# A change to a kernel

A Trainium2 kernel in Tile. Each change is traced through the code before it is run; then its result is given, and at the end why.

## The inputs

From the reference program:

~~~python
D_MODEL = 2048
BATCH = 1
SEQ = 256
DEPTH = 1
MEM_LEN = 256
G_CHUNK = 128
G_GROUPS = 8
G_GROUP_DIM = D_MODEL // 16
G_WIDTH = G_GROUPS * G_GROUP_DIM
M_HEADS = 4
M_QK_DIM = D_MODEL // 8
M_V_DIM = D_MODEL // 4
M_QK_WIDTH = M_HEADS * M_QK_DIM
M_V_WIDTH = M_HEADS * M_V_DIM
M_CHUNK = 64
M_CONV = 4
X_HEADS = 4
X_HEAD_DIM = D_MODEL // 8
X_WIDTH = X_HEADS * X_HEAD_DIM
N_BRANCH = 3
D_FF = ((-(-8 * D_MODEL // 3) + 255) // 256) * 256
ALPHA = (2 * DEPTH) ** 0.25
BETA = (8 * DEPTH) ** -0.25
IN_SPLITS = (G_WIDTH, G_WIDTH, 2 * M_QK_WIDTH, M_V_WIDTH, M_V_WIDTH,
             M_HEADS, M_HEADS, X_WIDTH, N_BRANCH * D_MODEL)
IN_WIDTH = sum(IN_SPLITS)
IN_OFFSETS = tuple(int(o) for o in np.cumsum(IN_SPLITS)[:-1])
F_GATE_OFFSET = sum(IN_SPLITS[:6])
LN_EPS = 1e-5
kernel_name = 'gmlp_mlstm_memxattn_deepnorm_hybrid'
_first_inputs = setup_inputs
_narrow_inputs = setup_inputs
~~~

The reference program's inputs, by name, type and shape:

~~~text
x: float32 [1, 256, 2048]
mem: float32 [1, 256, 2048]
mem_ln_g: float32 [2048]
mem_ln_b: float32 [2048]
w_in: float32 [1, 2048, 15368]
b_in: float32 [1, 15368]
g_ln_g: float32 [1, 1024]
g_ln_b: float32 [1, 1024]
g_ws: float32 [1, 8, 128, 128]
g_bs: float32 [1, 8, 128]
m_conv_w: float32 [1, 4, 2048]
m_conv_b: float32 [1, 2048]
m_norm_g: float32 [1, 2048]
x_w_kv: float32 [1, 2048, 2048]
w_pa: float32 [1, 1024, 2048]
w_pb: float32 [1, 2048, 2048]
w_pc: float32 [1, 1024, 2048]
w_out: float32 [1, 2048, 2048]
ln1_g: float32 [1, 2048]
ln1_b: float32 [1, 2048]
w_gu: float32 [1, 2048, 11264]
w_down: float32 [1, 5632, 2048]
ln2_g: float32 [1, 2048]
ln2_b: float32 [1, 2048]
~~~

## The kernel

This version passes the check below. Parts that the changes do not touch are left out, as marked.

~~~python
import math
from contextlib import ExitStack
import numpy as np
import concourse.bass as bass
import concourse.tile as tile
from concourse import mybir
from concourse.masks import make_identity
from concourse._compat import with_exitstack
F32 = mybir.dt.float32
F32R = mybir.dt.float32r
I32 = mybir.dt.int32
AF = mybir.ActivationFunctionType
ALU = mybir.AluOpType
AX = mybir.AxisListType
D = 2048
P = 128
NT = 2
T = 256
KT = D // P
DFF = 5632
NB = DFF // 512
H = 4
ALPHA = 2.0 ** 0.25
EPS = 1e-5
RAW_BUFS = 6
HL_BUFS = 4
SPLIT_AHEAD = 3
LOAD_AHEAD = 8
SIDE_NS = 1000
VERBOSE = False
W1, W2, W3 = 7, 9, 8
_PPN = [("cw0", 16), ("cw1", 16), ("cw2", 16), ("cw3", 16), ("cb", 16), ("bqk", 16), ("mg", 16), ("mb", 16),
        ("bqx", 8), ("bzu", 8), ("bzo", 16), ("mng", 16), ("bga", 16), ("bgb", 16), ("bgc", 16),
        ("g1", 16), ("b1", 16), ("g2", 16), ("b2", 16)]
PP, _o = {}, 0
for _n, _w in _PPN:
    PP[_n] = _o
    _o += _w
PP_N = _o
WAIT = "wait"
class Job:
    def __init__(self, form, src, act, n, evac, needs=None, bias=None, done=None, pre=None, fine=False):
        self.form = form
        self.src = src
        self.act = act
        self.n = n
        self.evac = evac
        self.needs = needs or {}
        self.pre = pre or {}
        self.bias = bias
        self.done = done
        self.ps = [None, None]
        self.pq = {}
        self.bc = None
        self.fine = fine
class Act:
    def __init__(self, parts, per):
        self.parts = parts
        self.per = per
    def sta(self, kt, hl, t):
        return self.parts[kt // self.per][:, kt % self.per, hl, t * P:(t + 1) * P]
    def both(self, kt):
        return self.parts[kt // self.per][:, kt % self.per].rearrange("p a b -> p (a b)")
    def hi(self, kt):
        return self.parts[kt // self.per][:, kt % self.per, 0, :]
    def one(self, kt, hl):
        return self.parts[kt // self.per][:, kt % self.per, hl, :]
    def pair(self, kt, hl):
        return self.parts[kt // self.per][:, kt % self.per:kt % self.per + 2, hl, :]
@with_exitstack
def layer_kernel(ctx: ExitStack, tc: tile.TileContext, xT_d, mem_d, memT_d, wi_d, wif_d, wkv_d,
                 wpa_d, wpb_d, wpc_d, wout_d, wgu_d, wdn_d, pp_d, bif_d, gws_d, gbs_d, bin_d, gln_d, out_d):
    nc = tc.nc
    ve, ac, te, gp, sy = nc.vector, nc.scalar, nc.tensor, nc.gpsimd, nc.sync
    ctx.enter_context(tc.manual_schedule())
    cst = ctx.enter_context(tc.tile_pool(name="cst", bufs=1))
    big = ctx.enter_context(tc.tile_pool(name="big", bufs=1))
    wp = ctx.enter_context(tc.tile_pool(name="wp", bufs=HL_BUFS))
    tmp = ctx.enter_context(tc.tile_pool(name="tmp", bufs=4))
    sm = ctx.enter_context(tc.tile_pool(name="sm", bufs=2))
    psA = ctx.enter_context(tc.tile_pool(name="psA", bufs=3, space=bass.MemoryType.PSUM))
    psT = ctx.enter_context(tc.tile_pool(name="psT", bufs=2, space=bass.MemoryType.PSUM))
    cnt = [0]
    def nm(s):
        cnt[0] += 1
        return f"{s}{cnt[0]}"
    def slot(tag, shape, dt=F32):
        return big.tile(shape, dt, tag=tag, name=nm(tag))
    def t2(shape=None, dt=F32):
        return tmp.tile(shape or [P, 512], dt, tag="t2", name=nm("t2"))
    def g4(shape=None):
        return tmp.tile(shape or [P, 4, T], F32, tag="g4", name=nm("g4"), bufs=2)
    def bc2():
        return tmp.tile([P, 512], F32, tag="bc", name=nm("bc"), bufs=2)
    def small(tag, shape, bufs=2, dt=F32):
        return sm.tile(shape, dt, tag=tag, name=nm(tag), bufs=bufs)
    def bank():
        return psT.tile([P, 512], F32, tag="tr", name=nm("tr"))
    def two(a):
        return a.rearrange("p (a b) -> p a b", a=2)
    def flat(a):
        return a.rearrange("p a b -> p (a b)")
    def both_kt(row):
        return row.unsqueeze(1).to_broadcast([P, 2, T])
    ident = cst.tile([P, P], F32, tag="ident", name="ident")
    upper = cst.tile([P, P], F32, tag="upper", name="upper")
    mskp = cst.tile([P, P], F32, tag="mskp", name="mskp")
    mskn = cst.tile([P, P], F32, tag="mskn", name="mskn")
    ones = cst.tile([P, P], F32, tag="ones", name="ones")
    oned = cst.tile([P, 2], F32, tag="oned", name="oned")
    epst = cst.tile([P, 1], F32, tag="epst", name="epst")
    pre = cst.tile([P, 1], F32, tag="pre", name="pre")
    pp = cst.tile([P, PP_N], F32, tag="pp", name="pp")
    def pv(name, i):
        o = PP[name] + i
        return pp[:, o:o + 1]
    def consts():
        make_identity(nc, ident)
        gp.memset(ones, 1.0)
        gp.memset(oned, 1.0 / D)
        gp.memset(epst, EPS)
        gp.affine_select(out=upper, in_=ones, pattern=[[1, P]], compare_op=ALU.is_ge,
                         fill=0.0, base=0, channel_multiplier=-1)
        gp.memset(mskp, 0.0)
        gp.affine_select(out=mskp, in_=mskp, pattern=[[1, P]], compare_op=ALU.is_ge,
                         fill=1.0e4, base=0, channel_multiplier=-1)
        gp.memset(mskn, 0.0)
        gp.affine_select(out=mskn, in_=mskn, pattern=[[-1, P]], compare_op=ALU.is_ge,
                         fill=-1.0e30, base=0, channel_multiplier=1)
    def rsqrt_ops(v):
        y = small("rsy", [P, NT], 3)
        q = small("rsq", [P, NT], 3)
        ve.tensor_scalar(v, v, EPS, None, ALU.add)
        ve.tensor_single_scalar(q.bitcast(I32), v.bitcast(I32), 1, ALU.arith_shift_right)
        ve.tensor_scalar(y.bitcast(I32), q.bitcast(I32), -1.0, float(0x5F3759DF), ALU.mult, ALU.add)
        ve.tensor_single_scalar(v, v, -0.5, ALU.mult)
        for _ in range(3):
            for t in range(NT):
                ve.scalar_tensor_tensor(q[:, t:t + 1], y[:, t:t + 1], y[:, t:t + 1], v[:, t:t + 1], ALU.mult, ALU.mult)
            for t in range(NT):
                ve.scalar_tensor_tensor(y[:, t:t + 1], q[:, t:t + 1], 1.5, y[:, t:t + 1], ALU.add, ALU.mult)
        return y
    def split_from(src, hi_ap, lo_ap):
        ac.activation(hi_ap, src, AF.Copy)
        ve.tensor_sub(lo_ap, src, hi_ap)
    def rows(cols):
        b = bank()
        for i, c in enumerate(cols):
            te.transpose(b[:, i * P:(i + 1) * P], c.to_broadcast([P, P]), ident)
        return b
    tasks = []
    class Task:
        def __init__(self, name, gen):
            self.name = name
            self.gen = gen
            self.free = name.startswith("conv")
    def add_task(name, gen):
        tasks.append(Task(name, gen))
    def run_side(budget):
        held = False
        for t in list(tasks):
            if not t.free:
                if held:
                    continue
                held = True
            while budget > 0:
                try:
# ... lines 168 to 176 left out
    def drain(name):
        for t in list(tasks):
            if t.name == name:
                n = sum(1 for _ in t.gen)
                tasks.remove(t)
                if n and VERBOSE:
                    print("forced", name, n)
    xraw = slot("s5", [P, KT, T])
    xT = Act([slot("s0", [P, 8, 2, T], F32R), slot("s1", [P, 8, 2, T], F32R)], 8)
    S = {}
    def task_mem():
        memr = slot("s2", [P, KT, T])
        st = small("st", [P, NT, 4, 6])
        mv = small("mv", [P, NT, 2])
        for t in range(NT):
            mn = slot("h0", [P, D])
            sy.dma_start(mn, mem_d[t * P:(t + 1) * P, :])
            for c in range(2):
# ... lines 195 to 211 left out
        yield WAIT
        rb = t2()
        ac.activation(rb, b, AF.Copy)
        memT = Act([slot("s3", [P, 8, 2, T], F32R), slot("s4", [P, 8, 2, T], F32R)], 8)
        S["memT"] = memT
        for k2 in range(8):
# ... lines 218 to 221 left out
            for kt in (2 * k2, 2 * k2 + 1):
                ac.activation(memT.one(kt, 0), memr[:, kt], AF.Identity, bias=pv("mb", kt), scale=pv("mg", kt))
                ve.tensor_scalar(memr[:, kt], memr[:, kt], pv("mg", kt), pv("mb", kt), ALU.mult, ALU.add)
            ve.tensor_sub(memT.pair(2 * k2, 1), a, memT.pair(2 * k2, 0))
            yield 1000
    def task_a():
        wT = tmp.tile([P, 8, P], F32, tag="g4", name=nm("wT"), bufs=2)
# ... lines 229 to 231 left out
        bsb = tmp.tile([P, 8, P], F32, tag="g4", name=nm("bsb"), bufs=2)
        sy.dma_start(bsb.rearrange("p a b -> p (a b)"), gbs_d.to_broadcast([P, 8 * P]))
        uT, v = S["uT"], S["v"]
        st = small("st", [P, NT, 4, 6])
        mv = small("mv", [P, NT, 2])
        for t in range(NT):
            for c in range(2):
                ve.bn_stats(st[:, t, c], v[:, t, c * 512:(c + 1) * 512])
            ve.bn_aggr(mv[:, t], st[:, t, 0:2])
            yield 1300
        var = small("var", [P, NT])
        ve.tensor_copy(var, mv[:, :, 1])
        rs = rsqrt_ops(var)
        yield 2500
        for c in range(2):
            lnb = []
            for r in range(2):
                bt = bc2()
                sy.dma_start(bt, gln_d[r:r + 1, c * 512:(c + 1) * 512].to_broadcast([P, 512]))
                lnb.append(bt)
            yield WAIT
            yield WAIT
            for t in range(NT):
                a = v[:, t, c * 512:(c + 1) * 512]
                ve.scalar_tensor_tensor(a, a, mv[:, t, 0:1], lnb[0], ALU.subtract, ALU.mult)
                ve.scalar_tensor_tensor(a, a, rs[:, t:t + 1], lnb[1], ALU.mult, ALU.add)
                yield 1200
        yaT = Act([slot("s6", [P, 8, 2, T], F32R)], 8)
        S["yaT"] = yaT
        for k2 in range(4):
            yield WAIT
            b = bank()
            for j in range(2):
                g = 2 * k2 + j
                for t in range(NT):
                    te.matmul(b[:, j * T + t * P:j * T + (t + 1) * P], v[:, t, g * P:(g + 1) * P], wT[:, g, :],
                              start=True, stop=True)
            yield WAIT
            y = t2()
            ve.tensor_tensor(y.rearrange("p (g t c) -> p g t c", g=2, t=NT),
                             b.rearrange("p (g t c) -> p g t c", g=2, t=NT),
                             bsb[:, 2 * k2:2 * k2 + 2].unsqueeze(2).to_broadcast([P, 2, NT, P]), ALU.add)
            ve.tensor_mul(two(y), two(y), uT[:, 2 * k2:2 * k2 + 2])
            split_from(two(y), yaT.pair(2 * k2, 0), yaT.pair(2 * k2, 1))
            yield 1800
    def task_c():
        kT, qT = S["kqT"][:, 0], S["kqT"][:, 1]
        vx = S["vx"]
        ycT = Act([slot("s3", [P, 8, 2, T], F32R)], 8)
        S["ycT"] = ycT
        for h in range(H):
            yield WAIT
            b = bank()
            for t in range(NT):
                for j in range(2):
                    te.matmul(b[:, t * T:(t + 1) * T], qT[:, 2 * h + j, t * P:(t + 1) * P],
                              kT[:, 2 * h + j, :], start=(j == 0), stop=(j == 1))
            yield WAIT
            b3 = b.rearrange("p (t m) -> p t m", t=NT)
            mx = small("mx", [P, NT])
            nb = small("nb", [P, NT])
            ssum = small("ss", [P, NT])
            ve.tensor_reduce(mx, b3, AX.X, ALU.max)
            ve.tensor_single_scalar(nb, mx, -1.0 / 16.0, ALU.mult)
            p = t2([P, NT, T])
            for t in range(NT):
                ac.activation(p[:, t], b3[:, t], AF.Exp, bias=nb[:, t:t + 1], scale=1.0 / 16.0,
                              accum_out=ssum[:, t:t + 1])
            yield 700
            rs = small("rsm", [P, NT])
            ve.reciprocal(rs, ssum)
            for t in range(NT):
                ve.tensor_single_scalar(p[:, t], p[:, t], rs[:, t:t + 1], ALU.mult)
            yield 600
            yield WAIT
            b = bank()
            for mt in range(NT):
                for t in range(NT):
                    te.transpose(b[:, mt * T + t * P:mt * T + (t + 1) * P], p[:, t, mt * P:(mt + 1) * P], ident)
            yield WAIT
            pT = t2([P, NT, T])
            ac.activation(flat(pT), b, AF.Copy)
            yield 0
            yield WAIT
            b = bank()
            for j in range(2):
                for mt in range(NT):
                    te.matmul(b[:, j * T:(j + 1) * T], vx[:, mt, h * T + j * P:h * T + (j + 1) * P],
                              pT[:, mt, :], start=(mt == 0), stop=(mt == 1))
            yield WAIT
            split_from(two(b), ycT.pair(2 * h, 0), ycT.pair(2 * h, 1))
            yield 600
    gM = cst.tile([P, NT, H], F32, tag="gM", name="gM")
    gR = cst.tile([P, 3, H], F32, tag="gR", name="gR")
    gE = cst.tile([P, NT, H], F32, tag="gE", name="gE")
    def task_gates():
        wf = tmp.tile([P, KT, 8], F32, tag="bc", name=nm("wf"), bufs=2)
        sy.dma_start(wf, wif_d)
        bf = slot("bf", [8, 1])
        sy.dma_start(bf, bif_d)
        yield WAIT
        wfs = tmp.tile([P, KT, 2, 8], F32R, tag="bc", name=nm("wfs"), bufs=2)
        ac.activation(wfs[:, :, 0, :], wf, AF.Copy)
        ve.tensor_sub(wfs[:, :, 1, :], wf, wfs[:, :, 0, :])
        yield 200
        yield WAIT
        b = bank()
        for kt in range(KT):
            te.matmul(b[0:8], wfs[:, kt, 0], xT.both(kt), start=(kt == 0), stop=False)
            te.matmul(b[0:8, 0:T], wfs[:, kt, 1], xT.hi(kt), start=False, stop=(kt == KT - 1))
            if kt % 8 == 7:
                yield WAIT
        zr = t2()[0:8, 0:T]
        ac.activation(zr, b[0:8, T:2 * T], AF.Identity, bias=bf)
        ve.tensor_add(zr, zr, b[0:8, 0:T])
# ... lines 347 to 351 left out
        yield WAIT
        z = slot("gz", [P, NT, 8])
        ve.tensor_copy(flat(z), b[:, 0:16])
        yield 200
        f = z[:, :, H:]
        e = slot("ge", [P, NT, H])
        s = slot("gs", [P, NT, H])
        q = slot("gq", [P, NT, H])
        a = slot("ga", [P, NT, H])
        ve.scalar_tensor_tensor(e, f, -1.0, f, ALU.mult, ALU.min)
        ac.activation(e, e, AF.Exp)
        yield WAIT
        ve.tensor_scalar(s, e, 2.0, None, ALU.add)
        ve.reciprocal(s, s)
        ve.tensor_mul(s, s, e)
        ve.tensor_mul(q, s, s)
        yield 800
        ve.tensor_scalar(a, q, 1.0 / 17.0, 1.0 / 15.0, ALU.mult, ALU.add)
        for k in (13, 11, 9, 7, 5, 3, 1):
            ve.tensor_mul(a, a, q)
            ve.tensor_scalar(a, a, 1.0 / k, None, ALU.add)
            yield 400
        ve.tensor_mul(a, a, s)
        ve.tensor_single_scalar(s, f, 0.0, ALU.min)
        lf = slot("glf", [P, NT, H])
        ve.scalar_tensor_tensor(lf, a, -2.0, s, ALU.mult, ALU.add)
        yield 600
        yield WAIT
        b = bank()
        lf2 = lf.rearrange("p t h -> p (t h)")
        te.matmul(b[:, 0:8], upper, lf2, start=True, stop=True)
        te.matmul(b[:, 8:16], ones, lf2, start=True, stop=True)
        yield WAIT
        bl = slot("gbl", [P, H])
        bc = slot("gbc", [P, NT, H])
        ve.tensor_copy(bl, b[:, 8:8 + H])
        ve.tensor_copy(bc, b[:, 0:8].rearrange("p (t h) -> p t h", t=NT))
        for t in range(NT):
            ve.tensor_sub(gR[:, t], z[:, t, 0:H], bc[:, t])
        ve.tensor_add(gR[:, 2], gR[:, 0], bl)
        yield 1000
        for t in range(3):
            yield WAIT
            b = rows([gR[:, t, h:h + 1] for h in range(H)])
            yield WAIT
            if t < 2:
                r = t2([P, H, P])
                ve.tensor_tensor(r, b.rearrange("p (h s) -> p h s", h=H),
                                 mskn.unsqueeze(1).to_broadcast([P, H, P]), ALU.add)
                ve.tensor_reduce(gM[:, t], r, AX.X, ALU.max)
                yield 1200
            else:
                m0 = slot("gm0", [P, H])
                ve.tensor_reduce(m0, b.rearrange("p (h s) -> p h s", h=H), AX.X, ALU.max)
                ve.tensor_tensor(gM[:, 1], gM[:, 1], m0, ALU.max)
                ve.tensor_tensor(gM[:, 1], gM[:, 1], bl, ALU.max)
                yield 800
        ve.tensor_single_scalar(gM[:, 0], gM[:, 0], 0.0, ALU.max)
        ve.tensor_add(gE, gM, bc)
        ac.activation(gE, gE, AF.Exp, scale=-1.0)
        yield 400
    def task_conv(h):
        zc, qk = S["zc", h], S["qk", h]
        for c in range(4):
            j = (2 * h + c) if c < 2 else (8 + 2 * h + c - 2)
            y = t2([P, T])
            ve.tensor_scalar(y, zc[:, c, 3:3 + T], pv("cw3", j), pv("cb", j), ALU.mult, ALU.add)
            for k in (2, 1, 0):
                ve.scalar_tensor_tensor(y, zc[:, c, k:k + T], pv(f"cw{k}", j), y, ALU.mult, ALU.add)
            yield 1250
            yield WAIT
            ac.activation(qk[:, c], y, AF.Silu)
    def task_mlstm(h):
        qk, vm, sg = S["qk", h], S["vm", h], S["sg", h]
        q, k = qk[:, 0:2], qk[:, 2:4]
        if h == 0:
            S["ybT"] = Act([slot("s2", [P, 8, 2, T], F32R), slot("s4", [P, 8, 2, T], F32R)], 8)
        ybT = S["ybT"]
        yield WAIT
        bm = rows([gM[:, t, h:h + 1] for t in range(NT)])
        bs = bank()
        for j in range(2):
            te.matmul(bs[:, 0:T], k[:, j, 0:P], q[:, j, :], start=(j == 0), stop=(j == 1))
        for j in range(2):
            te.matmul(bs[:, T:T + P], k[:, j, P:T], q[:, j, P:T], start=(j == 0), stop=(j == 1))
        yield WAIT
        e = t2()[:, 0:384]
        ve.scalar_tensor_tensor(e[:, 0:P], bm[:, 0:P], gR[:, 0, h:h + 1], mskp, ALU.subtract, ALU.max)
        ve.tensor_scalar(e[:, P:T], bm[:, P:T], gR[:, 2, h:h + 1], None, ALU.subtract)
        ve.scalar_tensor_tensor(e[:, T:384], bm[:, P:T], gR[:, 1, h:h + 1], mskp, ALU.subtract, ALU.max)
        ac.activation(e, e, AF.Exp, scale=-1.0)
        yield 700
        yield WAIT
        pT = t2()[:, 0:384]
        ve.scalar_tensor_tensor(pT, bs[:, 0:384], 1.0 / 16.0, e, ALU.mult, ALU.mult)
        yield 500
        yield WAIT
        bd = bank()
        te.matmul(bd[:, 0:2], pT[:, 0:P], ones[:, 0:2], start=True, stop=True)
        te.matmul(bd[:, 2:4], pT[:, P:T], ones[:, 0:2], start=True, stop=False)
        te.matmul(bd[:, 2:4], pT[:, T:384], ones[:, 0:2], start=False, stop=True)
        b0 = bank()
        te.matmul(b0, pT[:, 0:P], vm[:, 0], start=True, stop=True)
        yield WAIT
        dn = small("dn", [P, NT])
        ve.tensor_copy(dn, bd[:, 0:4].rearrange("p (t c) -> p t c", t=NT)[:, :, 0])
        ve.scalar_tensor_tensor(dn, dn, -1.0, dn, ALU.mult, ALU.max)
        ve.tensor_max(dn, dn, gE[:, :, h])
        rr = small("rr", [P, NT])
        ve.reciprocal(rr, dn)
        yield 600
        b1 = bank()
        te.matmul(b1, pT[:, P:T], vm[:, 0], start=True, stop=False)
        te.matmul(b1, pT[:, T:384], vm[:, 1], start=False, stop=True)
        st = small("st", [P, NT, 4, 6])
        mv = small("mv", [P, NT, 2])
        ve.bn_stats(st[:, 0, 0], b0)
        yield 600
        yield WAIT
        ve.bn_stats(st[:, 1, 0], b1)
        for t in range(NT):
            ve.bn_aggr(mv[:, t], st[:, t, 0:1])
        yield 800
        var = small("var", [P, NT])
        ve.tensor_mul(var, rr, rr)
        ve.tensor_mul(var, var, mv[:, :, 1])
        rs = rsqrt_ops(var)
        a = small("aa", [P, NT])
        na = small("na", [P, NT])
        ve.tensor_mul(a, rs, rr)
        ve.scalar_tensor_tensor(na, a, -1.0, mv[:, :, 0], ALU.mult, ALU.mult)
        yield 3000
        ys = []
        for t in range(NT):
            y = t2()
            ac.activation(y, (b0, b1)[t], AF.Identity, bias=na[:, t:t + 1], scale=a[:, t:t + 1])
            ys.append(y)
        for k2 in range(2):
# ... lines 490 to 495 left out
            yield WAIT
            w = t2()
            for j in range(2):
                c = 2 * k2 + j
                ve.scalar_tensor_tensor(w[:, j * T:(j + 1) * T], b[:, j * T:(j + 1) * T], pv("mng", 4 * h + c),
                                        sg[:, c], ALU.mult, ALU.mult)
            kt = 4 * h + 2 * k2
            split_from(two(w), ybT.pair(kt, 0), ybT.pair(kt, 1))
            yield 1300
    def comb(job, hf, out, bias=None):
        ps = job.ps[hf]
        if bias is None:
            ac.activation(out, ps[:, :, T:2 * T], AF.Copy)
        else:
            for c in range(2):
                ac.activation(out[:, c], ps[:, c, T:2 * T], AF.Identity, bias=pv(bias[0], bias[1] + 2 * hf + c))
        ve.tensor_add(out, out, ps[:, :, 0:T])
    def halves(f):
        def g(job):
            for hf in range(2):
                f(job, hf)
        return g
    def once(key, make):
        if key not in S:
            S[key] = make()
        return S[key]
    def ev_u(c):
        def f(job, hf):
            sl = once("s5", lambda: slot("s5", [P, 2, 2048]))
            once("uT", lambda: sl[:, 0].rearrange("p (a b) -> p a b", a=8))
            once("v", lambda: sl[:, 1].rearrange("p (a b) -> p a b", a=NT))
            kt = 4 * c + 2 * hf
            comb(job, hf, S["uT"][:, kt:kt + 2], ("bzu", 4 * c))
            if hf == 1:
                d = S["uT"][:, 4 * c:4 * c + 4]
                ac.activation(d, d, AF.Gelu_apprx_tanh)
        return halves(f)
    def ev_v(c):
        def f(job):
            d = S["v"][:, :, c * 512:(c + 1) * 512]
            ve.tensor_tensor(d, job.ps[0], job.bc.unsqueeze(1).to_broadcast([P, NT, 512]), ALU.add)
            ac.activation(d, d, AF.Gelu_apprx_tanh)
        return f
    def ev_kq(which, c):
        def f(job, hf):
            once("kqT", lambda: slot("s2", [P, 2, 8, T]))
            kt = 4 * c + 2 * hf
            comb(job, hf, S["kqT"][:, which, kt:kt + 2], ("bqx", 4 * c) if which else None)
        return halves(f)
    def ev_vx(c):
        def f(job):
            once("vx", lambda: slot("h0", [P, NT, 1024]))
            ac.activation(S["vx"][:, :, c * 512:(c + 1) * 512], job.ps[0], AF.Copy)
        return f
    def ev_gate(br, j):
        def f(job, hf):
            g = once(("g" + br, j), g4)
            comb(job, hf, g[:, 2 * hf:2 * hf + 2], ("bg" + br, 4 * j))
            if hf == 1:
                ac.activation(g, g, AF.Sigmoid)
        return halves(f)
    def ev_proj(br, j):
        def f(job, hf):
            mg = once("mg", lambda: slot("s5", [P, KT, T]))
            kt = 4 * j + 2 * hf
            m = mg[:, kt:kt + 2]
            g = S["g" + br, j][:, 2 * hf:2 * hf + 2]
            if br == "a":
                comb(job, hf, m)
                ve.tensor_mul(m, m, g)
                return
            t = two(t2())
            comb(job, hf, t)
            ve.tensor_mul(t, t, g)
            ve.tensor_add(m, m, t)
            if br == "b":
                mT = once("mgT", lambda: Act([slot("s3", [P, 8, 2, T], F32R), slot("s6", [P, 8, 2, T], F32R)], 8))
                split_from(m, mT.pair(kt, 0), mT.pair(kt, 1))
        return halves(f)
    def ev_zqk(h):
        def f(job, hf):
            zc = once(("zc", h), lambda: g4([P, 4, T + 4]))
            if hf == 0:
                gp.memset(zc[:, :, 0:3], 0.0)
            hd = once("hd", lambda: slot("s6", [P, 4, 1024]))
            S["qk", h] = hd[:, h % 2].rearrange("p (c t) -> p c t", c=4)
            S["vm", h] = hd[:, 2 + h % 2].rearrange("p (t c) -> p t c", t=NT)
            comb(job, hf, zc[:, 2 * hf:2 * hf + 2, 3:3 + T], ("bqk", (2 * h) if hf == 0 else (8 + 2 * h - 2)))
            if hf == 1:
                add_task(f"conv{h}", task_conv(h))
        return halves(f)
    def ev_vm(h):
        def f(job):
            ve.tensor_tensor(S["vm", h], job.ps[0], job.bc.unsqueeze(1).to_broadcast([P, NT, 512]), ALU.add)
        return f
    def ev_zo(h):
        def f(job, hf):
            sgs = once("sgs", lambda: slot("h0", [P, 2, 4, T]))
            S["sg", h] = sgs[:, h % 2]
            comb(job, hf, S["sg", h][:, 2 * hf:2 * hf + 2], ("bzo", 4 * h))
            if hf == 1:
                ac.activation(S["sg", h], S["sg", h], AF.Sigmoid)
                drain(f"conv{h}")
                add_task(f"ml{h}", task_mlstm(h))
        return halves(f)
    def warm(n, w):
        if n == 0:
            return
        b = psA.tile([P, 2, 512], F32, tag="acc", name=nm("warm"))
        for i in range(n):
            te.matmul(b[:, 0, 0:w], ones, ones[:, 0:w], start=True, stop=True)
    class Norm:
        def __init__(self, acc):
            self.acc = acc
            self.sa, self.sq = S["nst"][:, 1], S["nst"][:, 2]
            self.n = 0
        def half(self, hf):
            return self.acc[:, 2 * hf:2 * hf + 2]
        def add(self, hf):
            a = self.half(hf)
            if self.n == 0:
                ac.activation(self.sq, a, AF.Square)
                gp.tensor_copy(self.sa, a)
            else:
                q = two(t2())
                ac.activation(q, a, AF.Square)
                ve.tensor_add(self.sa, self.sa, a)
                gp.tensor_tensor(self.sq, self.sq, q, ALU.add)
            self.n += 1
        def fold(self):
            for s in (self.sa, self.sq):
                gp.tensor_tensor(s[:, 0], s[:, 0], s[:, 1], ALU.add)
        def add_last(self, kt0, job):
            a = [self.acc[:, kt0 + c] for c in range(4)]
            q = [two(t2()), two(t2())]
            for c in range(5):
                if c < 4:
                    ve.tensor_add(a[c], a[c], job.pq[c])
                    ac.activation(q[c // 2][:, c % 2], a[c], AF.Square)
                if c > 0:
                    ve.tensor_add(self.sa[:, 0], self.sa[:, 0], a[c - 1])
                if c < 3:
                    gp.tensor_tensor(self.sq[:, 0], self.sq[:, 0], q[c // 2][:, c % 2], ALU.add)
            ve.tensor_add(self.sq[:, 0], self.sq[:, 0], q[1][:, 1])
        def finish(self, post):
            warm(W1, P)
            c = small("lnc", [P, 2, NT])
            q = small("lnq", [P, NT])
            bs = [bank(), bank()]
            for i, s in enumerate((self.sa, self.sq)):
                for t in range(NT):
                    te.matmul(bs[i][:, 2 * t:2 * t + 2], s[:, 0, t * P:(t + 1) * P], oned, start=True, stop=True)
            warm(W2, P)
            for i in range(2):
                ve.tensor_copy(c[:, i], bs[i][:, 0:4].rearrange("p (t c) -> p t c", t=NT)[:, :, 0])
                if i == 0:
                    ve.tensor_mul(q, c[:, 0], c[:, 0])
# ... lines 653 to 656 left out
            ac.activation(sd, v, AF.Sqrt, bias=epst)
            ve.tensor_scalar(v, v, EPS, -0.5, ALU.add, ALU.mult)
            ve.reciprocal(rs, sd)
            for t in range(NT):
                ve.scalar_tensor_tensor(q[:, t:t + 1], rs[:, t:t + 1], rs[:, t:t + 1], v[:, t:t + 1], ALU.mult, ALU.mult)
            for t in range(NT):
                ve.scalar_tensor_tensor(rs[:, t:t + 1], q[:, t:t + 1], 1.5, rs[:, t:t + 1], ALU.add, ALU.mult)
            nr = small("nr", [P, NT])
            ve.tensor_mul(nr, rs, m)
# ... lines 666 to 668 left out
        def to_sbuf(self):
            r = S["nst"][:, 0]
            ac.activation(r[:, 0], self.rrow, AF.Copy)
            ac.activation(r[:, 1], self.nrow, AF.Copy)
            self.rsb, self.nsb = r[:, 0], r[:, 1]
        def mul(self, hf, eng, out):
            eng.tensor_tensor(out, self.half(hf), both_kt(self.rsb), ALU.mult)
        def sub(self, out, eng):
            eng.tensor_tensor(out, out, both_kt(self.nsb), ALU.subtract)
        def first(self, outs):
            for kt, o in enumerate(outs):
                ve.tensor_mul(o, self.acc[:, kt], self.rrow)
            for o in outs:
                ve.tensor_sub(o, o, self.nrow)
    def shift_sum(acc, hf):
        s = S["nst"][:, 0]
        a = acc[:, 2 * hf:2 * hf + 2]
        if hf == 0:
            gp.tensor_copy(s, a)
        else:
            gp.tensor_tensor(s, s, a, ALU.add)
    def shift_row(n2):
        s = S["nst"][:, 0]
        b = bank()
        for j in range(2):
            te.matmul(b[:, 0:T], ones, s[:, j], start=(j == 0), stop=(j == 1))
        yield WAIT
        c = s[:, 0]
        ac.activation(c, b[:, 0:T], AF.Copy, scale=1.0 / (2 * n2 * P))
        S["c"] = both_kt(c)
        yield WAIT
    def task_shift1():
# ... lines 701 to 709 left out
        for hf in range(4):
            a = acc[:, 2 * hf:2 * hf + 2]
            ve.tensor_tensor(a, a, S["c"], ALU.subtract)
            n.add(hf)
            yield 600
    def task_shift2():
        acc = S["acc"]
        yield WAIT
        yield from shift_row(8)
        for hf in range(8):
            a = acc[:, 2 * hf:2 * hf + 2]
            ve.tensor_tensor(a, a, S["c"], ALU.subtract)
            yield 600
    def ev_out(j):
        def f(job, hf):
            acc = S["acc"]
            kt = 4 * j + 2 * hf
            a = acc[:, kt:kt + 2]
            if job.form == "A2":
                n = S["n1"]
                if hf == 0:
                    n.fold()
                if hf == 1:
                    n.add_last(4 * j, job)
                    n.finish(W3)
                    S["x1T"] = Act([slot("s2", [P, 8, 2, T], F32R), slot("s4", [P, 8, 2, T], F32R)], 8)
                    n.to_sbuf()
                    x1_m(2, gp)
                    x1_first()
                    x1_m(1, ve)
                    x1_s(1)
                    x1_v(1, ve)
                return
            if j < 2:
                ve.scalar_tensor_tensor(a, a, ALPHA, job.ps[hf][:, :, 0:T], ALU.mult, ALU.add)
            else:
                if hf == 0:
                    assert "c" in S
                ve.tensor_add(a, a, job.ps[hf][:, :, 0:T])
            ve.tensor_add(a, a, job.ps[hf][:, :, T:2 * T])
            if j < 2:
                shift_sum(acc, 2 * j + hf)
                if j == 1 and hf == 1:
                    add_task("shift1", task_shift1())
            else:
                S["n1"].add(2 * j + hf)
        return halves(f)
    def x1_first():
        n, acc, x1T = S["n1"], S["acc"], S["x1T"]
        t = S["xt", 0] = two(t2())
        n.first([t[:, 0], t[:, 1]])
        x1_v(0, ve)
        for kt in range(2):
            ve.tensor_sub(x1T.one(kt, 1), acc[:, kt], x1T.one(kt, 0))
    def x1_m(hf, eng):
        S["xt", hf] = two(t2())
        S["n1"].mul(hf, eng, S["xt", hf])
    def x1_s(hf):
        S["n1"].sub(S["xt", hf], ve)
    def x1_v(hf, eng, js=(0, 1)):
        acc, x1T, t = S["acc"], S["x1T"], S["xt", hf]
        for j in js:
            kt = 2 * hf + j
            ac.activation(x1T.one(kt, 0), t[:, j], AF.Identity, bias=pv("b1", kt), scale=pv("g1", kt))
            eng.tensor_scalar(acc[:, kt], t[:, j], pv("g1", kt), pv("b1", kt), ALU.mult, ALU.add)
    def x1_l(hf):
        ve.tensor_sub(S["x1T"].pair(2 * hf, 1), S["n1"].half(hf), S["x1T"].pair(2 * hf, 0))
    def x1_step(k):
        if k + 1 < 8:
            x1_l(k + 1)
        if k + 2 < 8:
            x1_s(k + 2)
        if k + 3 < 8:
            x1_m(k + 3, gp)
        if k + 2 < 8:
            x1_v(k + 2, gp)
    def ev_ffgate(b):
        def f(job, hf):
            g = once(("hid", b), g4)
            comb(job, hf, g[:, 2 * hf:2 * hf + 2])
            if hf == 1:
                ac.activation(g, g, AF.Silu)
        return halves(f)
    def ev_ffup(b):
        def f(job, hf):
            g = S["hid", b][:, 2 * hf:2 * hf + 2]
            if hf == 0:
                tag = ("s5", "s6", "s3", "s1")[b % 4]
                S["hT", b] = slot(tag, [P, 4, 2, T], F32R)
            h = S["hT", b]
            u = two(t2())
            comb(job, hf, u)
            ve.tensor_mul(g, g, u)
            split_from(g, h[:, 2 * hf:2 * hf + 2, 0], h[:, 2 * hf:2 * hf + 2, 1])
        return halves(f)
    def ev_down(b, j, first, last):
        def f(job, hf):
            acc = S["acc"]
            kt = 4 * j + 2 * hf
            a = acc[:, kt:kt + 2]
            if job.form == "A2":
                n = once("n2", lambda: Norm(acc))
                if j < 3:
                    ve.tensor_add(a, a, job.ps[hf][:, :, 0:T])
                    n.add(2 * j + hf)
                    if j == 0 and hf == 1:
                        ac.activation(pre, epst, AF.Sqrt)
                    return
                if hf == 0:
                    n.fold()
                if hf == 1:
                    n.add_last(4 * j, job)
                    ln2()
                return
            ps = job.ps[hf]
            if first:
                ve.scalar_tensor_tensor(a, a, ALPHA, ps[:, :, 0:T], ALU.mult, ALU.add)
            else:
                ve.tensor_add(a, a, ps[:, :, 0:T])
            ve.tensor_add(a, a, ps[:, :, T:2 * T])
            if b == NB - 5:
                shift_sum(acc, 2 * j + hf)
        return halves(f)
    def ln2():
# ... lines 834 to 836 left out
        for i, (hf, eng) in enumerate(((0, ve), (6, gp), (1, ve), (2, ve), (3, ve), (7, gp), (4, ve), (5, ve))):
# ... lines 838 to 844 left out
            for j in range(2):
                kt = 2 * hf + j
                if eng is gp:
                    gp.tensor_scalar(a[:, j], a[:, j], pv("g2", kt), pv("b2", kt), ALU.mult, ALU.add)
                else:
                    ac.activation(a[:, j], a[:, j], AF.Identity, bias=pv("b2", kt), scale=pv("g2", kt))
            sy.dma_start(out_d[:, 2 * hf:2 * hf + 2], a)
    jobs = []
    def J(*a, **k):
        jobs.append(Job(*a, **k))
    def wi(c):
        return wi_d[c]
    def start(name, gen):
        return lambda: add_task(name, gen())
    lazy = lambda k: (lambda: S[k])
    X = lambda: xT
    def load_res():
        S["acc"] = slot("s0", [P, KT, T])
        S["nst"] = slot("h0", [P, 3, 2, T])
        sy.dma_start(S["acc"], xT_d)
    for c in range(2):
# ... lines 866 to 869 left out
    for c in range(2):
        J("A", wi(16 + c), X, 8, ev_kq(1, c), needs={7: lambda: drain("mem")} if c == 0 else None)
    for c in range(2):
        J("A", wkv_d[c], lazy("memT"), 8, ev_kq(0, c))
    for c in range(2):
        J("B", wkv_d[2 + c], lazy("memT"), 8, ev_vx(c),
          done=(lambda: [add_task("c", task_c()), add_task("gates", task_gates())]) if c == 1 else None)
    for j in range(4):
        J("A", wi(18 + j), X, 8, ev_gate("a", j), needs={0: lambda: drain("a")} if j == 0 else None)
        J("A", wpa_d[j], lazy("yaT"), 4, ev_proj("a", j))
    for h in range(H):
        n = {}
        if h == 0:
            n[0] = lambda: drain("c")
        J("A", wi(4 + h), X, 8, ev_zqk(h), needs=n)
        J("B", wi(8 + h), X, 8, ev_vm(h), bias=4096 + h * 512)
        J("A", wi(12 + h), X, 8, ev_zo(h),
          needs={7: (lambda: drain("gates"))} if h == 0 else {0: (lambda hh: (lambda: drain(f"ml{hh}")))(h - 1)})
    for j in range(4):
        J("A", wi(26 + j), X, 8, ev_gate("c", j))
        J("A", wpc_d[j], lazy("ycT"), 4, ev_proj("c", j))
    for j in range(4):
        n = {}
        if j == 0:
            n[0] = lambda: drain("ml3")
        if j == 3:
            n[2] = load_res
        J("A", wi(22 + j), X, 8, ev_gate("b", j))
        J("A", wpb_d[j], lazy("ybT"), 8, ev_proj("b", j), needs=n)
    for j in range(4):
        J("A2" if j == 3 else "A", wout_d[j], lazy("mgT"), 8, ev_out(j),
          needs={7: lambda: drain("shift1")} if j == 2 else None, fine=j == 3)
    def down(b0, nb):
        for j in range(4):
            act = (lambda bb, n: (lambda: Act([S["hT", bb + i] for i in range(n)], 4)))(b0, nb)
            last = b0 + nb == NB
            J("A2" if last else "A", wdn_d[j, 2 * b0:2 * (b0 + nb)], act, 2 * nb, ev_down(b0, j, b0 == 0, last),
              needs={0: lambda: drain("shift2")} if b0 == NB - 3 and j == 0 else None,
              done=start("shift2", task_shift2) if j == 3 and b0 == NB - 5 else None, fine=last and j == 3)
# ... lines 909 to 916 left out
    N = len(pieces)
    raw, hl, cur = {}, {}, [0]
    state = {"ld": 0, "sp": 0, "hi": 0}
    def load(i):
        job, k = pieces[i]
        r = wp.tile([P, 1024], F32, tag="raw", name=nm("raw"), bufs=RAW_BUFS)
        sy.dma_start(r, job.src[k])
        raw[i] = r
        if k == 0 and job.bias is not None:
            job.bc = bc2()
            o = job.bias
            sy.dma_start(job.bc, bin_d[0:1, o:o + 512].to_broadcast([P, 512]))
    def split(i):
        r = raw[i]
        h = wp.tile([P, 1024], F32R, tag="wh", name=nm("wh"), bufs=HL_BUFS + 1)
        ac.activation(h, r, AF.Copy)
        hl[i] = [h, None]
    def split_lo(i):
        l = wp.tile([P, 1024], F32R, tag="wl", name=nm("wl"))
        ve.tensor_sub(l, raw.pop(i), hl[i][0])
        hl[i][1] = l
    def mults(i):
        job, k = pieces[i]
# ... lines 940 to 942 left out
        def acc(hf):
            if job.ps[hf] is None:
                job.ps[hf] = psA.tile([P, 2, 512], F32, tag="acc", name=nm("acc"))
            return job.ps[hf]
        def acc2(c):
            if c not in job.pq:
                if c in (0, 3):
                    job.pq[c] = psA.tile([P, 2, 512], F32, tag="acc", name=nm("acc"))[:, 0, 0:T]
                else:
                    job.pq[c] = bank()[:, 0:T]
            return job.pq[c]
# ... lines 954 to 986 left out
    def xload(k):
        sy.dma_start(xraw[:, 2 * k:2 * k + 2], xT_d[:, 2 * k:2 * k + 2])
    def xsplit_hi(k):
        ac.activation(xT.pair(2 * k, 0), xraw[:, 2 * k:2 * k + 2], AF.Copy)
    def xsplit_lo(k):
        ve.tensor_sub(xT.pair(2 * k, 1), xraw[:, 2 * k:2 * k + 2], xT.pair(2 * k, 0))
    def advance(i):
        while state["ld"] < min(N, i + LOAD_AHEAD + 1) and state["ld"] < state["sp"] + RAW_BUFS:
            if state["ld"] < nx:
                xload(state["ld"])
            load(state["ld"])
            if state["ld"] == 2:
                sy.dma_start(pp, pp_d)
            state["ld"] += 1
# ... lines 1001 to 1017 left out
        job, k = pieces[i]
# ... lines 1019 to 1032 left out
def _pack(w):
    k, n = w.shape
    return w.reshape(k // 256, 2, 128, n // 512, 512).transpose(3, 0, 2, 1, 4).reshape(n // 512, k // 256, 128, 1024)
# ... lines 1036 to 1040 left out
    qk = np.concatenate([w[:, 2048:3072].reshape(D, 4, 256), w[:, 3072:4096].reshape(D, 4, 256)], axis=2).reshape(D, 2048)
# ... lines 1042 to 1069 left out
def kernel(**inputs):
# ... lines 1071 to 1076 left out
    for name, a in _prep(inputs).items():
        a = np.ascontiguousarray(a)
        arrays[f"in_{name}"] = a
        args.append(nc.dram_tensor(f"in_{name}", a.shape, _mybir.dt.from_np(a.dtype), kind="ExternalInput").ap())
    args.append(nc.dram_tensor("out_y", (128, 16, 256), _mybir.dt.float32, kind="ExternalOutput").ap())
# ... lines 1082 to 1086 left out
~~~

## The check

Each version is built for the chip and then run in the instruction-level simulator with its race detector on. The run must end, and the outputs must be finite and agree with the reference within bounds. A version can fail by a data race, a semaphore race, a deadlock, NaN or inf, wrong values, a read of memory that it has not written, or a refusal by the build. The simulator fills memory that was never written with NaN and refuses most reads of bytes that still belong to an earlier tile. Tile gives a tile its slot at its first write; tiles of one tag take their slots in the order in which the code first writes them, while other ready work may be reordered; a deadlock over slots is found when the kernel is built. The race detector takes semaphore waits and drains, with what follows from them, as order. Queue order serves between TensorE's matmuls and transposes, except in the row-tile case below; on another engine it does not order a compute instruction's write after an earlier compute instruction's read, whatever the distance. It also counts as data races, when nothing orders them, two engines on one PSUM bank and 32-partition quadrant, reads included; two matmuls from different row tiles of one tiling mode into one bank and quadrant; and two Pool instructions in which different Q7 cores both read or both write the same 16 partitions, the cores being counted from each operand's start partition. A wait on an engine's compute instruction covers its earlier compute instructions. Most reads of SBUF or PSUM bytes last written under another tensor's name are refused, padding included.

## Change 1, to the kernel above

~~~diff
--- before.py
+++ after.py
@@ -140,6 +140,12 @@
             for t in range(NT):
                 ve.scalar_tensor_tensor(y[:, t:t + 1], q[:, t:t + 1], 1.5, y[:, t:t + 1], ALU.add, ALU.mult)
         return y
+    def tr_(tag, bufs=4):
+        return tmp.tile([P, 2, T], F32R, tag=tag, name=nm(tag), bufs=bufs)
+    def three(out, sta, mov, start, stop):
+        te.matmul(out, sta[0], mov[0], start=start, stop=False)
+        te.matmul(out, sta[0], mov[1], start=False, stop=False)
+        te.matmul(out, sta[1], mov[0], start=False, stop=stop)
     def split_from(src, hi_ap, lo_ap):
         ac.activation(hi_ap, src, AF.Copy)
         ve.tensor_sub(lo_ap, src, hi_ap)
@@ -256,7 +262,7 @@
                 ve.scalar_tensor_tensor(a, a, mv[:, t, 0:1], lnb[0], ALU.subtract, ALU.mult)
                 ve.scalar_tensor_tensor(a, a, rs[:, t:t + 1], lnb[1], ALU.mult, ALU.add)
                 yield 1200
-        yaT = Act([slot("s6", [P, 8, 2, T], F32R)], 8)
+        yaT = Act([slot("s6", [P, 4, 2, T], F32R), slot("s6b", [P, 4, 2, T], F32R)], 4)
         S["yaT"] = yaT
         for k2 in range(4):
             yield WAIT
@@ -276,16 +282,24 @@
             yield 1800
     def task_c():
         kT, qT = S["kqT"][:, 0], S["kqT"][:, 1]
-        vx = S["vx"]
+        vf = S["vx"]
+        vx = slot("s4", [P, 2, NT, 1024], F32R)
         ycT = Act([slot("s3", [P, 8, 2, T], F32R)], 8)
         S["ycT"] = ycT
         for h in range(H):
+            o = slice(h * T, (h + 1) * T)
+            split_from(vf[:, :, o], vx[:, 0, :, o], vx[:, 1, :, o])
+            yield 600
+            kh, kl, qh, ql = tr_("t2"), tr_("t2"), tr_("bc", 2), tr_("bc", 2)
+            split_from(kT[:, 2 * h:2 * h + 2], kh, kl)
+            split_from(qT[:, 2 * h:2 * h + 2], qh, ql)
+            yield 1200
             yield WAIT
             b = bank()
             for t in range(NT):
+                ts = slice(t * P, (t + 1) * P)
                 for j in range(2):
-                    te.matmul(b[:, t * T:(t + 1) * T], qT[:, 2 * h + j, t * P:(t + 1) * P],
-                              kT[:, 2 * h + j, :], start=(j == 0), stop=(j == 1))
+                    three(b[:, t * T:(t + 1) * T], (qh[:, j, ts], ql[:, j, ts]), (kh[:, j], kl[:, j]), j == 0, j == 1)
             yield WAIT
             b3 = b.rearrange("p (t m) -> p t m", t=NT)
             mx = small("mx", [P, NT])
@@ -309,15 +323,16 @@
                 for t in range(NT):
                     te.transpose(b[:, mt * T + t * P:mt * T + (t + 1) * P], p[:, t, mt * P:(mt + 1) * P], ident)
             yield WAIT
-            pT = t2([P, NT, T])
-            ac.activation(flat(pT), b, AF.Copy)
-            yield 0
+            ph, pl = tr_("t2"), tr_("t2")
+            split_from(two(b), ph, pl)
+            yield 600
             yield WAIT
             b = bank()
             for j in range(2):
+                o = slice(h * T + j * P, h * T + (j + 1) * P)
                 for mt in range(NT):
-                    te.matmul(b[:, j * T:(j + 1) * T], vx[:, mt, h * T + j * P:h * T + (j + 1) * P],
-                              pT[:, mt, :], start=(mt == 0), stop=(mt == 1))
+                    three(b[:, j * T:(j + 1) * T], (vx[:, 0, mt, o], vx[:, 1, mt, o]), (ph[:, mt], pl[:, mt]),
+                          mt == 0, mt == 1)
             yield WAIT
             split_from(two(b), ycT.pair(2 * h, 0), ycT.pair(2 * h, 1))
             yield 600
@@ -412,6 +427,7 @@
         yield 400
     def task_conv(h):
         zc, qk = S["zc", h], S["qk", h]
+        assert h == 0 or ("spl", h - 1) in S
         for c in range(4):
             j = (2 * h + c) if c < 2 else (8 + 2 * h + c - 2)
             y = t2([P, T])
@@ -424,6 +440,12 @@
     def task_mlstm(h):
         qk, vm, sg = S["qk", h], S["vm", h], S["sg", h]
         q, k = qk[:, 0:2], qk[:, 2:4]
+        kh, kl, qh, ql = [tr_("t2") for _ in range(4)]
+        split_from(k, kh, kl)
+        yield 600
+        split_from(q, qh, ql)
+        S["spl", h] = True
+        yield 600
         if h == 0:
             S["ybT"] = Act([slot("s2", [P, 8, 2, T], F32R), slot("s4", [P, 8, 2, T], F32R)], 8)
         ybT = S["ybT"]
@@ -431,9 +453,9 @@
         bm = rows([gM[:, t, h:h + 1] for t in range(NT)])
         bs = bank()
         for j in range(2):
-            te.matmul(bs[:, 0:T], k[:, j, 0:P], q[:, j, :], start=(j == 0), stop=(j == 1))
+            three(bs[:, 0:T], (kh[:, j, 0:P], kl[:, j, 0:P]), (qh[:, j], ql[:, j]), j == 0, j == 1)
         for j in range(2):
-            te.matmul(bs[:, T:T + P], k[:, j, P:T], q[:, j, P:T], start=(j == 0), stop=(j == 1))
+            three(bs[:, T:T + P], (kh[:, j, P:T], kl[:, j, P:T]), (qh[:, j, P:T], ql[:, j, P:T]), j == 0, j == 1)
         yield WAIT
         e = t2()[:, 0:384]
         ve.scalar_tensor_tensor(e[:, 0:P], bm[:, 0:P], gR[:, 0, h:h + 1], mskp, ALU.subtract, ALU.max)
@@ -446,12 +468,16 @@
         ve.scalar_tensor_tensor(pT, bs[:, 0:384], 1.0 / 16.0, e, ALU.mult, ALU.mult)
         yield 500
         yield WAIT
+        ph, pl = [tmp.tile([P, 512], F32R, tag="t2", name=nm("t2"))[:, 0:384] for _ in range(2)]
+        split_from(pT, ph, pl)
+        yield 500
+        yield WAIT
         bd = bank()
         te.matmul(bd[:, 0:2], pT[:, 0:P], ones[:, 0:2], start=True, stop=True)
         te.matmul(bd[:, 2:4], pT[:, P:T], ones[:, 0:2], start=True, stop=False)
         te.matmul(bd[:, 2:4], pT[:, T:384], ones[:, 0:2], start=False, stop=True)
         b0 = bank()
-        te.matmul(b0, pT[:, 0:P], vm[:, 0], start=True, stop=True)
+        three(b0, (ph[:, 0:P], pl[:, 0:P]), (vm[:, 0, 0], vm[:, 1, 0]), True, True)
         yield WAIT
         dn = small("dn", [P, NT])
         ve.tensor_copy(dn, bd[:, 0:4].rearrange("p (t c) -> p t c", t=NT)[:, :, 0])
@@ -461,8 +487,9 @@
         ve.reciprocal(rr, dn)
         yield 600
         b1 = bank()
-        te.matmul(b1, pT[:, P:T], vm[:, 0], start=True, stop=False)
-        te.matmul(b1, pT[:, T:384], vm[:, 1], start=False, stop=True)
+        three(b1, (ph[:, P:T], pl[:, P:T]), (vm[:, 0, 0], vm[:, 1, 0]), True, False)
+        three(b1, (ph[:, T:384], pl[:, T:384]), (vm[:, 0, 1], vm[:, 1, 1]), False, True)
+        S["num", h] = True
         st = small("st", [P, NT, 4, 6])
         mv = small("mv", [P, NT, 2])
         ve.bn_stats(st[:, 0, 0], b0)
@@ -569,7 +596,11 @@
             ve.tensor_mul(t, t, g)
             ve.tensor_add(m, m, t)
             if br == "b":
-                mT = once("mgT", lambda: Act([slot("s3", [P, 8, 2, T], F32R), slot("s6", [P, 8, 2, T], F32R)], 8))
+                if "mgT" not in S:
+                    m0 = slot("s3", [P, 8, 2, T], F32R)
+                    S["mgT"] = Act([m0[:, 0:4], m0[:, 4:8], slot("s6", [P, 4, 2, T], F32R),
+                                    slot("s6b", [P, 4, 2, T], F32R)], 4)
+                mT = S["mgT"]
                 split_from(m, mT.pair(kt, 0), mT.pair(kt, 1))
         return halves(f)
     def ev_zqk(h):
@@ -577,16 +608,21 @@
             zc = once(("zc", h), lambda: g4([P, 4, T + 4]))
             if hf == 0:
                 gp.memset(zc[:, :, 0:3], 0.0)
-            hd = once("hd", lambda: slot("s6", [P, 4, 1024]))
-            S["qk", h] = hd[:, h % 2].rearrange("p (c t) -> p c t", c=4)
-            S["vm", h] = hd[:, 2 + h % 2].rearrange("p (t c) -> p t c", t=NT)
+            hd = once("hd", lambda: slot("s6", [P, 1024]))
+            once("vms", lambda: slot("s6b", [P, 2, NT, 512], F32R))
+            S["qk", h] = hd.rearrange("p (c t) -> p c t", c=4)
             comb(job, hf, zc[:, 2 * hf:2 * hf + 2, 3:3 + T], ("bqk", (2 * h) if hf == 0 else (8 + 2 * h - 2)))
             if hf == 1:
                 add_task(f"conv{h}", task_conv(h))
         return halves(f)
     def ev_vm(h):
         def f(job):
-            ve.tensor_tensor(S["vm", h], job.ps[0], job.bc.unsqueeze(1).to_broadcast([P, NT, 512]), ALU.add)
+            v = g4([P, NT, 512])
+            ve.tensor_tensor(v, job.ps[0], job.bc.unsqueeze(1).to_broadcast([P, NT, 512]), ALU.add)
+            S["vm", h] = S["vms"]
+            if h > 0:
+                assert ("num", h - 1) in S
+            split_from(v, S["vms"][:, 0], S["vms"][:, 1])
         return f
     def ev_zo(h):
         def f(job, hf):
~~~

### Trace

**Step 1. The hunks in order.**
- New helpers: `tr_` gives a [P,2,256] F32R tile (2048 B) under a given tag; `three` issues hi·hi, hi·lo and lo·hi.
- `yaT` becomes two 8192 B tiles, tags `s6` and `s6b`, `per` 4.
- `task_c`: `vx` becomes a 16384 B F32R tile on `s4`. `kh`, `kl`, `ph`, `pl` are on `t2` (4 slots); `qh`, `ql` on `bc` (2 slots). Matmuls go through `three`.
- `task_conv`: an assert on `("spl", h - 1)`.
- `task_mlstm`: four `t2` tiles for k and q, two more for pT, `three` into `bs`, `b0`, `b1`, and flags `spl` and `num`.
- `ev_proj`: `mgT` is four parts, from `s3` (two halves), `s6` and `s6b`.
- `ev_zqk`: `hd` shrinks to 4096 B, one buffer for all heads; `vms` is [P,2,2,512] F32R on `s6b`.
- `ev_vm`: a `g4` temporary, an assert on `num`, and a split into `vms`.

**Step 2. Is there space?** The old `s6` was 8·2·256·4 = 16384 B. The new `s6` is at most 8192 B (`yaT`, `mgT`, `hT`; `hd` is 4096), and `s6b` is 8192 B. The sum is the same. `s4` already held 16384 B for `memT`. `t2` and `bc` tiles stay at 2048 B, and the `ev_vm` temporary is 4096 B against 4160 B for `zc`. There is no growth.

**Step 3. Do the views line up?** `Act` indexes `parts[kt // per][:, kt % per]`. For mgT, kt 0 to 3 is `m0[:, 0:4]`, 4 to 7 `m0[:, 4:8]`, 8 to 11 `s6`, 12 to 15 `s6b`. Pairs start at even kt, so none crosses a part. `two(b)` in `task_c` gives [P, mt, tokens], as `flat(pT)` did. `vm[:, 0, 0]` is hi of token tile 0 and `vm[:, 1, 1]` is lo of tile 1; each is [P,512]. The second `o` of a head is recomputed at the top of the next. Each `three` takes F32R on both sides, and each byte is written by a `split_from` under the same tile. The dropped product is lo·lo, which is small.

**Step 4. PSUM groups.** In `task_c` the t=0 group runs j=0 (start) to j=1 (stop), six matmuls, before t=1 starts in the other half of the bank. The Trainium skill's PSUM page says a start clears bits over the whole bank, not data. The first group is complete by then, so nothing later adds to it. `bs` is the same with columns 0:256 and 256:384. `b1` is start, five continuations, stop. `split_from(two(b), ph, pl)` has ScalarE and then VectorE read one bank; the subtract needs `ph`, so the second waits on the first. It has one PSUM input.

**Step 5. Big slots handed on.** Does `vx` on `s4` meet a live `memT`? `task_c` is added by `done` of the last `wkv` job, the last reader. `ybT` takes `s4` in `task_mlstm(0)`, after `drain("c")` at `wi(4)`. `hd` and `vms` follow `yaT`, last read by `wpa_d[3]`, issued before `wi(4)`. `mgT` follows both after `drain("ml3")`. Every holder's last access is in program order before the new first write.

**Step 6. `t2` in `task_c`.** Head 0: kh slot 0, kl 1, p 2, ph 3, pl on a slot that kh or kl has left. Before pl, the score matmuls that read kh and kl are issued. Head 1: kh, kl (p transposed already), p, ph and pl again take slots whose readers are issued. The last head runs alike. The main jobs alongside are gate a and `ev_proj("a")`, which return before `two(t2())`. This tag closes.

**Step 7. `bc`, two slots.** `qh`, `ql` fill both; the next head's pair follows issued matmuls. Can `job.bc` of `vm(0)` land among them? `load` runs `LOAD_AHEAD` 8, so that piece loads at `wi(4)` piece 0, where `drain("c")` also stands. If `task_gates` had not yet written `wfs`, the order bc0, wf, wfs would leave `wfs` waiting on a later evacuation, with ScalarE stuck ahead of the weight splits. With a 1000 ns budget a piece and a WAIT ending the turn, a head costs about nine turns: 600+1200, WAIT, WAIT, 700+600, WAIT, WAIT, 600 and WAIT, WAIT, 600. Four heads need about 36 turns, and gates needs two or three more; gate a and wpa have 4·(8+4) = 48 pieces, and since a job's last piece gives no turn they supply 4·(7+3) = 40. The margin is about two turns. `run_side` and the main loop are partly left out, so the count is an estimate; no printed line breaks it.

**Step 8. `t2` in `task_mlstm`.** kh, kl, qh, ql fill all four slots. Suppose a conv `y` came between the two splits: kh, kl and qh are held until the matmuls that need ql, so ql would then wait on `y`. The assert closes this from one side: conv(h) starts after `S["spl", h - 1]`. From the other, `drain(f"conv{h}")` precedes `add_task(f"ml{h}")`. Then e, pT, ph, pl reuse slots whose matmuls are issued. At the peak, pT, ph, pl and one conv `y` make four; later y0, y1, w and one `y` make four as well. `ev_proj("c")` first takes a `t2` about twelve pieces after ml3 starts, past the `bs` matmuls.

**Step 9. Do the asserts hold?** ml(h) is added at the end of `zo(h)`. Turns: 600+600 sets `spl` in about turn two; WAIT; `bs` and WAIT; 700, WAIT; 500, WAIT; 500, WAIT; `bd`/`b0` and WAIT; 600, then `num` in about turn eight or nine. conv(h+1) is added after eight pieces of `zqk(h+1)`, the vm(h+1) evacuation comes after sixteen. Both flags are set earlier. For h=0, gates is drained at `zo(0)` piece 7, so ml0 is not held behind it.

**Step 10. The single `hd` and `vms`.** conv(1) overwrites `hd` after ml0's splits have read it; the write of `qk[:, c]` on ScalarE trails a VectorE read, which Tile orders with a semaphore. `vms` for head 1 is written after ml0's `b1` matmuls are issued, so Tile orders that too. The last head, 3, has no successor; `mgT` follows it.

**Step 11. `g4`, two slots.** Order is zc0, v0, zc1, v1. zc0 is read by conv0, drained in `zo(0)`, before zc1's `gp.memset`. v0 ends in its own evacuation. Gate c tiles follow conv3. No three are live.

**Step 12. Weighing.** No certain fault was found. The riskiest new access is ql of `task_mlstm` on the fourth `t2` slot, closed by `assert h == 0 or ("spl", h - 1) in S` together with the conv drain in `ev_zo`. What remains is a slot deadlock over `bc` or an assert, if the unseen budget code differs from the estimate. The forecast is a pass.

Verdict before the run: it passes the check (chance of passing: 77 in 100).

### Result

The version passed the check.

## Why change 1 passed

A near version deadlocked:

~~~text
DeadlockException: Deadlock detected!
Tile raw661_4156 (needed by I-4157, InstDMACopy from kernel.py::959) is waiting for a slot of tag 'raw' of pool 'wp' (bufs=6); all of that tag's slots are held by raw633_4001, raw636_4023, raw639_4046, raw642_4068, raw646_4098, raw656_4132.
Tile bc655_4127 (needed by I-4131, InstTensorTensor from kernel.py::151) is waiting for a slot of tag 'bc' of pool 'tmp' (bufs=2); all of that tag's slots are held by bc647_4100, bc654_4126.
If the tiles on a line above must be live at the same time, raise bufs= for their tag or give some of them another tag.
  line 1118, in kernel: with _tile.TileContext(nc) as tc:
~~~

From that version to this one:

~~~diff
--- before.py
+++ after.py
@@ -441,5 +441,5 @@
         qk, vm, sg = S["qk", h], S["vm", h], S["sg", h]
         q, k = qk[:, 0:2], qk[:, 2:4]
-        kh, kl, qh, ql = tr_("t2"), tr_("t2"), tr_("bc", 2), tr_("bc", 2)
+        kh, kl, qh, ql = [tr_("t2") for _ in range(4)]
         split_from(k, kh, kl)
         yield 600
~~~

The easiest place to break is the four split tiles of `task_mlstm`. The line `kh, kl, qh, ql = [tr_("t2") for _ in range(4)]` keeps it right, because `t2` never holds a weight job's bias row.

The rule is the code's. `bc` has two slots, and `load` takes one with `job.bc = bc2()` well before `ev_vm` reads it. `ml{h}` is added at the end of `zo(h)`, just when the row for `vm(h+1)` comes within `LOAD_AHEAD`.

The near version put `qh` and `ql` on `bc`. In its message bc655, needed by I-4131, a tensor subtract, finds bc647 and bc654 holding both slots. By name order, bc647 (straight after raw646) is likely the bias row, bc654 `qh` and bc655 `ql`. `qh` is freed only by the score matmuls, which need `ql`. The row is freed only by the VectorE add in `ev_vm`, later than the stuck subtract in the order that `tc.manual_schedule()` fixes on each engine. `split_lo`, on VectorE too, stops as well, which likely keeps the six raw slots full: the message's first line.

With four `t2` slots, `ql` needs no bias row released. The drain of `conv{h}` before `add_task(f"ml{h}", ...)` and the `spl` assert keep conv's `y` from between the splits.

On a chip. No chip run of this version is shown, and a pass in the simulator leaves that open.

The trace in hindsight. The forecast was right. Step 8 decided it: four tiles on four `t2` slots, guarded by the conv drain and the `spl` assert. Step 7 described the same kind of cycle, a bias row on `bc` with ScalarE stuck ahead of the weight splits, but only for `task_c` and gates. It never asked what `task_mlstm` would meet on `bc`, which the near run shows.

One count is loose: step 4 gives `b1` as start, five continuations, stop, but its two `three` calls issue six matmuls, a start and five continuations of which the last carries the stop; nothing rests on it. The nine turns per head, 36 turns, 48 pieces and the `s6` sizes recount. Steps 7 and 9 rested on left-out budget code; the pass settles their doubts, that the `bc` order in `task_c` and gates builds and that both asserts hold.

To carry over. When a side task interleaved with prefetched jobs gains tiles that must be live together, check whether their tag also holds a row that a load takes early and a later job frees; count both against the tag's slots.
